# A change to a kernel

A Trainium2 kernel in raw Bass. Each change is traced through the code before it is run; then its result is given, and at the end why.

## The inputs

From the reference program:

~~~python
D_MODEL = 1024
BATCH = 1
SEQ = 256
DEPTH = 2
MLA_HEADS = 6
MLA_NOPE = 64
MLA_ROPE = 32
MLA_V = 64
MLA_Q_RANK = 256
MLA_KV_RANK = 128
ATTN_Q_BLOCK = 128
RET_HEADS = 5
RET_DK = 64
RET_DV = 64
RET_CHUNK = 128
MOBA_HEADS = 5
MOBA_DH = 64
MOBA_BLOCK = 256
MOBA_TOPK = 3
MOBA_Q_CHUNK = 64
ROPE_THETA = 10000.0
LN_EPS = 1e-5
RMS_EPS = 1e-6
D_FF = 2816
N_EXPERTS = 8
TOP_K = 2
D_FF_EXPERT = 3584
DN_ALPHA = (2 * DEPTH) ** 0.25
DN_BETA = (8 * DEPTH) ** -0.25
W_MLA_OUT = MLA_HEADS * MLA_V
W_RET_OUT = RET_HEADS * RET_DV
W_MOBA_OUT = MOBA_HEADS * MOBA_DH
MIX_WIDTH = W_MLA_OUT + W_RET_OUT + W_MOBA_OUT
IN_SIZES = (MLA_Q_RANK, MLA_KV_RANK, MLA_ROPE,
            RET_HEADS * RET_DK, RET_HEADS * RET_DK, RET_HEADS * RET_DV, RET_HEADS * RET_DV,
            MOBA_HEADS * MOBA_DH, MOBA_HEADS * MOBA_DH, MOBA_HEADS * MOBA_DH)
D_IN = sum(IN_SIZES)
N_DENSE = (DEPTH + 1) // 2
N_MOE = DEPTH // 2
DEPTH_2 = 1
N_MEM = 256
D_MIX = D_MODEL
D_SGU = D_MIX // 2
def setup_inputs(seed=0):
    out = dict(first_inputs(seed))
    for name, value in second_inputs(seed + 1).items():
        if name != "x":
            out[name + "_2"] = value
    return out
def setup_inputs(seed=0):
    import zlib
    import numpy as np
    out = dict(_drawn_inputs(seed))
    spreads = {}
    factors = {'q_norm_g': 8.0,
     'kv_norm_g': 4.52,
     'beta_mla': 5.297,
     'beta_moba': 7.538,
     'ffn1_norm_2': 6.266,
     'mix_norm_2': 3.067,
     'sgu_ln_g_2': 8.0,
     'sgu_ln_b_2': 8.0,
     'out_norm_a_2': 5.529,
     'out_norm_b_2': 5.196,
     'cross_norm_2': 8.0,
     'mem_norm_2': 8.0,
     'ffn2_norm_2': 8.0,
     'final_norm_2': 2.755}
    for name, (base, spread) in spreads.items():
        noise = np.random.default_rng([zlib.crc32(name.encode()), seed]).standard_normal(out[name].shape)
        drawn = base * np.exp(spread * noise) if base else spread * noise
        out[name] = __import__('jax').numpy.asarray(drawn.astype(out[name].dtype))
    for name, factor in factors.items():
        out[name] = (out[name] * factor).astype(out[name].dtype)
    return out
~~~

## The kernel

This version passes the check below. Parts that the changes do not touch are left out, as marked.

~~~python
from contextlib import ExitStack
from math import lcm
import numpy as np
import concourse.bass as bass
from concourse import mybir
ALU = mybir.AluOpType
ACT = mybir.ActivationFunctionType
F32 = mybir.dt.float32
F32R = mybir.dt.float32r
I32 = mybir.dt.int32
AX = mybir.AxisListType.X
P = 128
T = 2
S = T * P
D = 1024
KD = D // P
CW = 2048
RAW = 6
SPLIT = 3
LEAD = SPLIT - 1
FU = 256
UNROLL = lcm(RAW, SPLIT, 3) // 3
LB = 3 * UNROLL
DEPTH = 2
ALPHA = (2 * DEPTH) ** 0.25
# ... lines 26 to 37 left out
D_FF, D_FFE, NE = 2816, 3584, 8
U_FF = D_FF // FU
U_E = D_FFE // FU
U_MOE = NE * U_E
# ... lines 42 to 63 left out
MLA_SQUARES_AT, SUMS_AT, GATES_AT, NORM_AT = 11, 12, 15, 16
MIX_TURNS = ((0, 2, 4), (2, 3, 5), (3, 5, 0), (5, 7, 1), (7, 8, 2))
# ... lines 66 to 72 stand in the diff
DIL_STEPS = DIL_H + 3
WK_BANKS, WQ_BANKS, WIDE_BANKS = (5, 6, 4, 5), (6, 7, 0, 1), (6, 7, 0, 1)
SUMS_OUT2 = (6, 0, 7, 1)
MEM_BANKS, TURN_BANKS = (4, 5, 6, 4), (2, 3, 4, 5)
# ... lines 77 to 86 left out
COLS = {}
# ... lines 88 to 90 left out
    COLS[_name] = _n
    _n += _w
NCOL = _n
# ... lines 94 to 104 left out
AT, WIDTH = {}, []
for _name, _ws in STREAM:
    AT[_name] = len(WIDTH)
# ... lines 108 to 112 left out
def _by_layer(*parts, skip=()):
    return [(f"{n}{l}", c) for l in LAYERS for n, c in parts if f"{n}{l}" not in skip]
# ... lines 115 to 130 stand in the diff
    "ev": _by_layer(("uq", 4)) + [("wk", 4), ("wq", 4)],
    "resid": [(n, 4) for n in ("o0", "f0", "o1", "f1", "f2", "out2", "xo", "f3")],
# ... lines 133 to 153 left out
class Chunk:
    def __init__(self, base, it=0):
        self.raw = base % RAW
        self.split = base % SPLIT
        self.width = WIDTH[base]
        self.base = base
        self.n = base + LB * it
        self.landed = 16 * (base // RAW + 1) + (16 * (LB // RAW)) * it
# ... lines 162 to 168 left out
def program(nc, stream, x_in, mem_in, pos_in, consts, route_in, cols_in, rows_in, ws_in, blank_in, out):
    with ExitStack() as ctx:
# ... lines 171 to 173 left out
        def sem(name):
            if name not in sems:
                sems[name] = ctx.enter_context(nc.semaphore(name))
            return sems[name]
        def at(stage, kind, count):
            if stage == "f1" and kind in UNIT_KINDS:
                return sem(f"f1_{kind}"), count
            return sem(kind), count + before(stage, kind)
        def unit_sem(stage, kind):
            return sem(f"f1_{kind}" if stage == "f1" else kind)
# ... lines 184 to 196 left out
        x = sb("resid", [P, T, D])
        r = sb("r", [P, T, D])
        xth = sb("xth", [P, KD, S], F32R)
        xtl = sb("xtl", [P, KD, S], F32R)
# ... lines 201 to 209 left out
        bc = sb("bc", [P, 2, D])
        cst = sb("cst", [P, CONST_W])
        cols = sb("cols", [P, NCOL])
        bn = sb("bn", [P, 2, 6])
        mv = sb("mv", [P, T, 2])
# ... lines 215 to 218 left out
        sd = sb("sd", [P, 4])
        rstd = sb("rstd", [P, 4])
        gs = sb("gs", [P, 4, 16])
        eps = sb("eps", [P, 2])
# ... lines 223 to 233 left out
        ps = [ctx.enter_context(nc.psum_tensor(f"ps{b}", [P, 512], F32)) for b in range(8)]
# ... lines 235 to 237 left out
        ident = const("ident")
# ... lines 239 to 243 left out
        yrow = hflat[:, 0:2 * T * D].rearrange("p (t c n) -> p t c n", t=T, c=2)
        a = 2 * T * D
        route = hflat[:, a:a + 4 * P].rearrange("p (n s) -> p n s", n=4)
        earlier, ones, slots = (route[:, n, :] for n in range(3))
# ... lines 248 to 250 left out
        spread = qc[:, :, :, :].rearrange("p t h d -> p (t h d)")[:, 0:S]
# ... lines 252 to 269 left out
        used = sem("used")
        def f32(ap):
            return ap.bitcast(F32)
# ... lines 273 to 306 left out
            pool.dma_start(ident, consts[:, CONST_AT["ident"][0]:CONST_AT["ident"][1]]).then_inc(sem("ident_in"), 16)
            pool.dma_start(cols[:, :], cols_in).then_inc(sem("cols_in"), 16)
            pool.wait_ge(*at("emb", "x", 1))
            pool.dma_start(cst[:, 0:CONST_AT["ident"][0]], consts[:, 0:CONST_AT["ident"][0]]).then_inc(sem("const_in"), 16)
            pool.dma_start(posi[:, :], pos_in).then_inc(sem("pos_in"), 16)
            chained = [0]
            def link(ins):
                chained[0] += 1
                ins.then_inc(sem("pool_chain"), 1)
                pool.wait_ge(sem("pool_chain"), chained[0])
# ... lines 317 to 345 left out
                    pool.wait_ge(sem("e_oa"), e + 2)
                    pool.wait_ge(sem("e_od"), e + 2)
                    pool.dma_start(sum_rows[e * P:(e + 1) * P, :], r[:, e % 2, :]).then_inc(sem("y_out"), 16)
                    pool.wait_ge(sem("y_out"), 16 * (e + 1))
                    pool.sem_inc(sem("y_kept"), 1)
                pool.sem_inc(sem("y_kept"), 2)
# ... lines 352 to 408 left out
                pool.wait_ge(sem("final"), t + 1)
# ... lines 410 to 412 left out
        def _(pe):
# ... lines 414 to 419 left out
            def split_done(stage, k):
                if stage in SPREAD:
                    pe.wait_ge(*at(stage, "xt", k + 1))
                else:
                    pe.wait_ge(*at(stage, "xt", (k // 2 + 1) * dict(RAISED["xt"])[stage] // (KD // 2)))
            def transpose_spread(stage, src, banks, ready):
                for t in range(T):
                    pe.wait_ge(*ready(t))
                    for b in range(4):
                        for k in (b, b + 4):
                            m = pe.transpose(ps[banks[b]][:, (k // 4) * S + t * P:(k // 4) * S + (t + 1) * P],
                                             src[:, t, k * P:(k + 1) * P], ident)
                        if t == T - 1:
                            m.then_inc(sem("tr"), 1)
            def transpose_x(stage, src, kn=KD, banks=(0, 1, 2, 3), ready=None):
                for t in range(T):
                    pe.wait_ge(*(ready(t) if ready else at(stage, "x", t + 1)))
                    for k in range(kn):
                        m = pe.transpose(ps[banks[k // 2]][:, (k % 2) * S + t * P:(k % 2) * S + (t + 1) * P],
                                         src[:, t, k * P:(k + 1) * P], ident)
                        if t == T - 1 and (k % 2 == 1 or k == kn - 1):
                            m.then_inc(sem("tr"), 1)
            def turn_tile(stage, t):
                pe.wait_ge(*at(stage, "x", t + 1))
                for k in range(KD):
# ... lines 445 to 452 stand in the diff
                    if g == 1 and course:
                        course()
                    per = kn // chunks
                    for j in range(chunks):
                        c = Chunk(n)
# ... lines 458 to 474 left out
            def turned_part(name, w, banks, ready, free):
# ... lines 476 to 491 left out
                if q == 3:
                    m.then_inc(used, 1)
            def ffn(name, units, ready=None):
# ... lines 495 to 501 stand in the diff
                            wh = whi[:, c.split, :].rearrange("p (k n) -> p k n", k=4)
                            wl = wlo[:, c.split, :].rearrange("p (k n) -> p k n", k=4)
                            for k in range(4):
                                kk = 4 * j + k
                                tile_split(ready, t, kk)
                                m = mm3(ps[t][:, :], xth[:, kk, t * P:(t + 1) * P], xtl[:, kk, t * P:(t + 1) * P],
                                        wh[:, k, :], wl[:, k, :], start=(kk == 0), stop=(kk == 7))
                            if t == T - 1:
                                m.then_inc(used, 1)
# ... lines 511 to 523 left out
                def down(c, u, first, last, tiles=range(T)):
# ... lines 525 to 548 left out
                def unit(u, base, it, first):
                    gate_up(Chunk(base, it), Chunk(base + 1, it))
                    down(Chunk(base + 2, it), u - 1, first, False)
                    turn(u)
                def second_unit(a, b, c):
                    for j, w in enumerate((a, b)):
# ... lines 555 to 564 left out
                        m.then_inc(used, 1)
                    down(c, 0, True, False)
                    turn(1)
                def turn_part(u, t):
                    pe.wait_ge(*at(name, "hu", 2 * u + 1 + t))
                    for k in range(2):
                        m = pe.transpose(ps[2 + t][:, k * P:(k + 1) * P], hs[:, t, k * P:(k + 1) * P], ident)
                    m.then_inc(unit_sem(name, "ut"), 1)
                def last_unit(u, base):
                    gate_up(Chunk(base), Chunk(base + 1))
# ... lines 575 to 581 stand in the diff
                second_unit(*(Chunk(first_chunk + 2 + n) for n in range(3)))
                loops = (units - 3) // UNROLL
                with pe.Fori(0, loops) as it:
                    for j in range(UNROLL):
                        unit(it * UNROLL + 2 + j, first_chunk + 5 + 3 * j, it, False)
# ... lines 587 to 590 left out
            def experts():
# ... lines 592 to 604 left out
                def gate_up(q, a, b):
                    for j, c in enumerate((a, b)):
# ... lines 607 to 609 left out
                        for k in range(4):
                            kk = 4 * j + k
# ... lines 612 to 618 stand in the diff
                    wl = wlo[:, c.split, :].rearrange("p (k n) -> p k n", k=2)
                    for n in range(2):
# ... lines 621 to 626 stand in the diff
                    for k in range(2):
                        m = pe.transpose(ps[1][:, k * P:(k + 1) * P], hs[:, 0, k * P:(k + 1) * P], ident)
                    m.then_inc(sem("e_ut"), 1)
                def turn_gates():
                    pe.wait_ge(sem("rt_gated"), 1)
                    pe.wait_ge(sem("e_gx"), 2)
# ... lines 633 to 644 stand in the diff
                    gate_up(q, Chunk(base, rounds), Chunk(base + 1, rounds))
                    if j in GATHER_AT and e is not None:
                        if j == GATHER_AT[0] and isinstance(e, int) and e == 0:
                            pe.wait_ge(sem("rt_spread"), 1)
                        turn_rows(e + 1, GATHER_AT.index(j))
                    if j == 1 and not (isinstance(u, int) and u == 1):
                        pe.wait_ge(sem("e_oa"), e)
                        pe.wait_ge(sem("e_od"), e)
                    if not (isinstance(u, int) and u == 0):
                        down(Chunk(base + 2, rounds), u - 1, 1 - q if j == 0 else q, j == 1, j == 0)
                    turn(u)
# ... lines 656 to 677 left out
                expert(0, 0, 0)
# ... lines 679 to 688 stand in the diff
                if t == 0:
# ... lines 690 to 703 left out
                if t == 1:
                    m.then_inc(used, 1)
            def dilated_step(i):
# ... lines 707 to 733 left out
                def outputs(n):
                    pt = probt[:, n % 2, :]
                    pe.wait_ge(*at("dil", "pt", n + 1))
                    if n >= 2:
                        pe.wait_ge(*at("dil", "o", n - 1))
                    col = C_PAIR2 + W_PAIR2 * (n // 2) + 2 * P + HD * (n % 2)
                    v = [h[:, t, col:col + HD] for t in range(T)]
                    o = ps[B_O + n % 2]
                    pe.matmul(o[:, 0:HD], pt[:, 0:P], v[0], start=True, stop=True)
                    pe.matmul(o[:, HD:2 * HD], pt[:, P:2 * P], v[0], start=True, stop=False)
                    pe.matmul(o[:, HD:2 * HD], pt[:, 2 * P:3 * P], v[1], start=False, stop=True).then_inc(sem("od"), 1)
# ... lines 745 to 757 left out
                m.then_inc(sem("tr"), 1)
# ... lines 759 to 797 left out
            def mixer(l, xt_stage):
# ... lines 799 to 899 left out
                def outputs(i):
                    kind, n = WORK[i]
                    pt = probt[:, i % 2, :]
                    pe.wait_ge(*at(hd, "pt", i + 1))
                    if i >= 2:
                        pe.wait_ge(*at(hd, "o", i - 1))
                    if kind == "mla":
                        v = [vc[:, t, n, :] for t in range(T)]
                    else:
                        p, s = PAIR_OF[WORK[i]]
                        v = [h[:, t, pair_columns(p, 2, s, 1)] for t in range(T)]
                    o = ps[B_O + i % 2]
                    pe.matmul(o[:, 0:HD], pt[:, 0:P], v[0], start=True, stop=True)
                    pe.matmul(o[:, HD:2 * HD], pt[:, P:2 * P], v[0], start=True, stop=False)
                    pe.matmul(o[:, HD:2 * HD], pt[:, 2 * P:3 * P], v[1], start=False, stop=True).then_inc(sem("od"), 1)
# ... lines 915 to 934 left out
                    m.then_inc(sem("tr"), 1)
# ... lines 936 to 986 left out
                first = AT[f"o{l}"] + 2
# ... lines 988 to 1008 left out
            for l in range(DEPTH):
                mixer(l, xt_stage)
                if l == 1:
# ... lines 1012 to 1020 left out
                    m.then_inc(used, 1)
# ... lines 1022 to 1035 left out
                with pe.If(overfull == 0):
                    experts()
# ... lines 1038 to 1044 stand in the diff
                for n, (j, t) in enumerate(((0, 0), (0, 1), (1, 0), (1, 1))):
                    in2_part(g, j, t)
# ... lines 1047 to 1093 left out
        def _(act):
            cursor = [0]
            chained = [0]
            def link(ins):
                chained[0] += 1
                ins.then_inc(sem("act_chain"), 1)
                act.wait_ge(sem("act_chain"), chained[0])
# ... lines 1101 to 1105 left out
            def advance(upto):
                while cursor[0] <= min(upto, NCHUNK - 1):
                    hi(Chunk(cursor[0]))
                    cursor[0] += 1
            def split_x(stage, gain=None, kn=KD, dst=xth, banks=(0, 1, 2, 3)):
                if stage in SPREAD:
                    for k in range(KD):
# ... lines 1113 to 1115 left out
                        act.activation(xth[:, k, :], ps[banks[k % 4]][:, (k // 4) * S:(k // 4 + 1) * S], ACT.Copy,
                                       scale=cols[:, gain + k:gain + k + 1]).then_inc(sem("xh"), 1)
                    return
                for b in range((kn + 1) // 2):
                    act.wait_ge(*at(stage, "tr", b + 1))
                    ks = range(2 * b, min(2 * b + 2, kn))
                    if gain is None:
                        act.activation(dst[:, 2 * b:2 * b + 2, :], ps[banks[b]][:, :].rearrange("p (k s) -> p k s", k=2),
                                       ACT.Copy).then_inc(sem("xh"), 1)
                        continue
                    for k in ks:
                        act.activation(dst[:, k, :], ps[banks[b]][:, (k % 2) * S:(k % 2 + 1) * S], ACT.Copy,
                                       scale=cols[:, gain + k:gain + k + 1]).then_inc(sem("xh"), 1)
            def ln_roots(stage, ready):
                act.wait_ge(*ready)
                link(act.activation(x[:, 1, :], r[:, 1, :], ACT.Copy, accum_out=ss[:, 0:1]))
                link(act.activation(ss[:, 1:2], ss[:, 0:1], ACT.Copy, scale=-1.0 / D))
                act.wait_ge(*at(stage, "mv", 1))
                act.activation(sd[:, 0:1], mv[:, 0, 1:2], ACT.Sqrt, bias=eps[:, 0:1]).then_inc(sem("sd"), 1)
                link(act.activation(x[:, 1, :], r[:, 1, :], ACT.Square, bias=ss[:, 1:2], accum_out=ss[:, 2:3]))
                act.activation(sd[:, 1:2], ss[:, 2:3], ACT.Sqrt, bias=eps[:, 0:1], scale=1.0 / D).then_inc(sem("sd"), 1)
            def split_tile(stage, t):
                for b in range(2):
# ... lines 1139 to 1144 stand in the diff
                act.activation(sd[:, 0:1], mv[:, 0, 1:2], ACT.Sqrt, bias=eps[:, 0:1]).then_inc(sem("sd"), 1)
                advance(upto)
                split_tile(stage, 0)
                act.wait_ge(*ready)
# ... lines 1149 to 1151 left out
                act.activation(sd[:, 1:2], ss[:, 2:3], ACT.Sqrt, bias=eps[:, 0:1], scale=1.0 / D).then_inc(sem("sd"), 1)
                split_tile(stage, 1)
            def rms_roots(stage, tile_ready, junk, src):
                for t in range(T):
# ... lines 1156 to 1158 left out
                    act.activation(sd[:, t:t + 1], ss[:, t:t + 1], ACT.Sqrt, bias=eps[:, 1:2], scale=1.0 / D).then_inc(
                        sem("sd"), 1)
# ... lines 1161 to 1168 left out
            def ffn(name, units, scaled=None, aside=None):
                first_chunk = AT[name]
                def unit(u, base, it, chunks, banks=(0, 1), last=False):
# ... lines 1172 to 1176 left out
                    for t in range(T):
                        act.activation(sg[:, t, :], ps[banks[t]][:, 0:FU], ACT.Silu,
                                       scale=rstd[:, t:t + 1] if scaled else 1.0).then_inc(unit_sem(name, "sg"), 1)
# ... lines 1180 to 1204 left out
            def experts():
# ... lines 1206 to 1210 left out
                def outputs(e, q, done):
                    act.wait_ge(sem("y_kept"), e + 1)
                    act.wait_ge(*done)
                    act.activation(r[:, q, 0:512], ps[2 + 4 * q][:, :], ACT.Copy).then_inc(sem("e_oa"), 1)
                def unit(e, q, j, base, rounds, u, chunks=3):
                    n = base + LEAD
                    for i in range(chunks - 1):
                        hi(Chunk(n + i, rounds))
                    act.wait_ge(used, base + LB * rounds + 2)
                    act.activation(sg[:, 0, :], ps[0][:, 0:FU], ACT.Silu).then_inc(sem("e_sg"), 1)
                    if j in GATHER_AT and e is not None:
                        g = GATHER_AT.index(j)
                        gathered(1 - q, g, 2 * (e + 1) + g + 1)
                    hi(Chunk(n + chunks - 1, rounds))
                    act.wait_ge(sem("e_ut"), u + 1)
                    act.activation(hth[:, 0:2, 0:P], ps[1][:, 0:2 * P].rearrange("p (k s) -> p k s", k=2), ACT.Copy).then_inc(
                        sem("e_hh"), 1)
                    if j == 0 and chunks == 3:
                        outputs(e - 1, 1 - q, (used, base + LB * rounds + 3))
                def expert(e, q, rounds, last=False):
                    base = first_chunk - 1
                    ahead = None if last else e
                    if isinstance(e, int) and e == 0:
                        unit(e, q, 0, first_chunk, 0, 0, chunks=2)
                        act.wait_ge(sem("rt_turned"), 1)
                        act.activation(spread, ps[4][:, 0:S], ACT.Copy).then_inc(sem("rt_spread"), 1)
# ... lines 1237 to 1247 left out
                act.sem_inc(sem("e_oa"), 1)
                for g in range(2):
                    gathered(0, g, g + 1)
                advance(first_chunk + LEAD - 1)
                expert(0, 0, 0)
# ... lines 1253 to 1260 stand in the diff
                               accum_out=rsum[:, n, 0:1])
                act.activation(prob[:, n % 2, P:3 * P], prob[:, n % 2, P:3 * P], ACT.Exp, bias=nmax[:, n, 1:2], scale=-1.0,
                               accum_out=rsum[:, n, 1:2]).then_inc(sem("p"), 1)
            def evac_in2(g, t):
                act.wait_ge(*group_done("in2", g, t))
                act.activation(h[:, t, IN2_AT[g]:IN2_AT[g] + IN2_WIDTHS[g]], ps[in_bank(g, t)][:, 0:IN2_WIDTHS[g]],
                               ACT.Gelu if g < 2 else ACT.Copy, scale=rstd[:, t:t + 1]).then_inc(sem(f"ev{t}"), 1)
            def evac_turned(name, dst, b, banks):
                act.wait_ge(*bank_done(name, b))
                act.activation(dst[:, 2 * b:2 * b + 2, :], ps[banks[b]][:, :].rearrange("p (k s) -> p k s", k=2),
                               ACT.Copy).then_inc(sem("ev"), 1)
# ... lines 1272 to 1285 left out
            def mixer(l):
# ... lines 1287 to 1296 left out
                def split_mix(part):
                    a, b, bank = MIX_TURNS[part]
                    act.wait_ge(*at(f"mix{l}", "tr", part + 1))
                    for k in range(a, b):
                        act.activation(xth[:, k, :], ps[bank][:, (k - a) * S:(k - a + 1) * S], ACT.Copy,
                                       scale=cols[:, COLS[f"mix{l}"] + k:COLS[f"mix{l}"] + k + 1]).then_inc(sem("xh"), 1)
                def step(i):
# ... lines 1304 to 1315 left out
                    if i == GATES_AT:
                        act.wait_ge(*at(st, "ev0", IN_GROUPS))
                        act.wait_ge(*at(st, "ev1", IN_GROUPS))
                        act.activation(h[:, :, 0:RET_H * HD], h[:, :, C_RG:C_RG + RET_H * HD], ACT.Tanh,
                                       scale=0.5).then_inc(sem(f"gate{l}"), 1)
# ... lines 1321 to 1358 left out
            ln_roots("emb", (sem("x_in1"), 16))
# ... lines 1360 to 1362 left out
            for l in range(DEPTH):
                mixer(l)
                advance(AT[f"o{l}"] + 5)
                ln_by_tile(f"ln1_{l}", at(f"o{l}", "resid", 4), AT[f"o{l}"] + 6)
                if l == 1:
                    advance(AT["router"] + LEAD)
                    act.wait_ge(sem("rt_max"), 1)
                    for t in range(T):
                        act.activation(lg[:, 1, t, :], lg[:, 0, t, :], ACT.Exp, bias=small[:, 0, t:t + 1]).then_inc(
# ... lines 1372 to 1374 left out
                else:
# ... lines 1376 to 1380 left out
                    with act.Else():
# ... lines 1382 to 1392 stand in the diff
                act.wait_ge(sem("angle"), 1)
                act.activation(rot[:, 4], rot[:, 2], ACT.Sin).then_inc(sem("sines"), 1)
                act.activation(rot[:, 5], rot[:, 2], ACT.Sin, scale=0.5).then_inc(sem("sines"), 1)
                act.wait_ge(sem("mem_in"), 16)
# ... lines 1397 to 1403 stand in the diff
            squares_of_x("nmix", lambda t: at("f2", "resid", 2 * t + 2))
            advance(AT["in2"] + 3)
            act.wait_ge(*at("nmix", "rs", 1))
# ... lines 1407 to 1412 left out
            for b in range(2):
                act.activation(wst[:, 4 * b:4 * b + 4, :], ps[b][:, :].rearrange("p (g j) -> p g j", g=4),
                               ACT.Copy).then_inc(sem("ws_t"), 1)
# ... lines 1416 to 1441 left out
            last = AT["wq"] + 3
            for b in range(2):
                evac_turned("wq", qt, b, WQ_BANKS)
            for i in range(X_H):
# ... lines 1446 to 1448 left out
                for t in range(T):
                    m = act.activation(prob[:, i % 2, t * S:(t + 1) * S], ps[2 + i % 2][:, t * S:(t + 1) * S], ACT.Exp,
                                       bias=nmax[:, i, t:t + 1], scale=rstd[:, t:t + 1], accum_out=rsum[:, i, t:t + 1])
# ... lines 1452 to 1462 left out
        def _(dve):
            cursor = [0]
            chained = [0]
            def link(ins):
                chained[0] += 1
                ins.then_inc(sem("dve_chain"), 1)
                dve.wait_ge(sem("dve_chain"), chained[0])
            def lo(c):
                dve.wait_ge(hi_done, c.n + 1)
                dve.tensor_tensor(wlo[:, c.split, 0:c.width], raw[:, c.raw, 0:c.width], f32(whi[:, c.split, 0:c.width]),
                                  ALU.subtract).then_inc(lo_done, 1)
            def advance(upto):
                while cursor[0] <= min(upto, NCHUNK - 1):
                    lo(Chunk(cursor[0]))
                    cursor[0] += 1
            def split_x(stage, gain=None, kn=KD, dsth=xth, dstl=xtl, banks=(0, 1, 2, 3)):
# ... lines 1479 to 1483 left out
                                                 op0=ALU.mult, op1=ALU.subtract).then_inc(sem("xt"), 1)
# ... lines 1485 to 1489 left out
                                          f32(dsth[:, 2 * b:2 * b + 2, :]), ALU.subtract).then_inc(sem("xt"), 1)
# ... lines 1491 to 1498 left out
                            m.then_inc(sem("xt"), 1)
# ... lines 1500 to 1504 left out
                                      f32(xth[:, 4 * b:4 * b + 4, cut]), ALU.subtract).then_inc(sem("xt"), 1)
            def layer_norm(stage, row, tile, upto=0):
# ... lines 1507 to 1511 left out
                dve.bn_aggr(mv[:, 0, :], bn[:, :, :].rearrange("p a s -> p (a s)")).then_inc(sem("mv"), 1)
# ... lines 1513 to 1532 left out
            def sums(stage, dst, a, b, t, banks=(4, 5, 6, 7)):
                for n in range(2):
                    cut = slice(512 * n, 512 * n + 512)
                    p = ps[banks[2 * t + n]][:, :]
                    if b == 1.0:
                        m = dve.scalar_tensor_tensor(out=dst[:, t, cut], in0=x[:, t, cut], scalar=float(a), in1=p,
                                                     op0=ALU.mult, op1=ALU.add)
                    else:
                        m = dve.scalar_tensor_tensor(out=dst[:, t, cut], in0=p, scalar=float(b), in1=x[:, t, cut],
                                                     op0=ALU.mult, op1=ALU.add)
                    m.then_inc(sem("resid"), 1)
                dve.wait_ge(*at(stage, "resid", 2 * t + 2))
# ... lines 1545 to 1558 left out
            def ffn(name, units, gated=False, scaled=None, aside=None):
                first_chunk = AT[name]
                def unit(u, base, it, chunks, pair, banks=(0, 1), last=False):
# ... lines 1562 to 1578 left out
                    if last:
                        for t in range(T):
                            dve.wait_ge(*at(name, "hh", u + 1 + t))
                            dve.tensor_tensor(htl[:, 0:2, t * P:(t + 1) * P], ps[2 + t][:, 0:S].rearrange("p (k s) -> p k s", k=2),
                                              f32(hth[:, 0:2, t * P:(t + 1) * P]), ALU.subtract).then_inc(unit_sem(name, "ht"), 1)
                        return
                    dve.wait_ge(*at(name, "hh", u + 1))
                    dve.tensor_tensor(htl[:, 0:2, :], ps[2][:, :].rearrange("p (k s) -> p k s", k=2),
                                      f32(hth[:, 0:2, :]), ALU.subtract).then_inc(unit_sem(name, "ht"), 1)
# ... lines 1588 to 1595 left out
                with dve.Fori(0, loops) as it:
                    for j in range(UNROLL):
                        unit(it * UNROLL + 2 + j, first_chunk + 5 + 3 * j, it, 3, it * (UNROLL // 2) + 1 + j // 2)
# ... lines 1599 to 1604 stand in the diff
                    dve.wait_ge(sem("e_gh"), n)
                    cut = slice(q * P, (q + 1) * P)
                    dve.tensor_tensor(xtl[:, 4 * g:4 * g + 4, cut], ps[4 + g][:, :].rearrange("p (k s) -> p k s", k=4),
                                      f32(xth[:, 4 * g:4 * g + 4, cut]), ALU.subtract).then_inc(sem("e_gx"), 1)
                def outputs(e, q, done):
# ... lines 1610 to 1620 stand in the diff
                    dve.wait_ge(sem("e_sg"), u + 1)
                    dve.tensor_tensor(hs[:, 0, :], sg[:, 0, :], ps[0][:, FU:2 * FU], ALU.mult).then_inc(sem("e_h"), 1)
# ... lines 1623 to 1632 stand in the diff
                    base = first_chunk - 1
                    ahead = None if last else e
                    if isinstance(e, int) and e == 0:
                        unit(e, q, 0, first_chunk, 0, 0, chunks=2)
                    else:
                        unit(e, q, 0, base, rounds, U_E * e)
                    unit(e, q, 1, base + 3, rounds, U_E * e + 1)
                    for lo_u, hi_u in ((2, 6), (6, 10), (10, U_E)):
                        if lo_u == 6:
                            for j in range(lo_u, hi_u):
# ... lines 1643 to 1648 stand in the diff
                                unit(None, q, -1, base + 3 * j, rounds + it, U_E * e + j + it * 2)
                for t in range(T):
                    m = dve.tensor_scalar(onehot[:, t], slots, lg[:, 6, t, 0:1], None, ALU.is_equal)
                m.then_inc(sem("rt_one"), 1)
                dve.sem_inc(sem("e_od"), 1)
# ... lines 1654 to 1661 left out
                expert(0, 0, 0)
# ... lines 1663 to 1677 stand in the diff
                link(dve.tensor_tensor(row1, lg[:, 6], first_row.unsqueeze(1).to_broadcast([P, T, NE]), ALU.add))
                link(dve.scalar_tensor_tensor(out=row1, in0=row1, scalar=1.0, in1=lg[:, 3], op0=ALU.add, op1=ALU.mult))
                dve.tensor_reduce(later, row1, AX, ALU.max)
                link(dve.tensor_reduce(both, row1, AX, ALU.add))
# ... lines 1682 to 1805 left out
                                                 in1=f32(xth[:, k, :]), op0=ALU.mult, op1=ALU.subtract).then_inc(sem("xt"), 1)
# ... lines 1807 to 1889 left out
            layer_norm("emb", 0, lambda t: dve.wait_ge(sem(f"x_in{t}"), 16))
# ... lines 1891 to 1894 left out
            for l in range(DEPTH):
                mixer(l)
                advance(AT[f"o{l}"] + 5)
# ... lines 1898 to 1903 stand in the diff
                    dve.wait_ge(used, AT["router"] + 1)
# ... lines 1905 to 1940 left out
                    with dve.Else():
                        dve.sem_inc(sem("e_od"), NE + 1)
# ... lines 1943 to 1963 stand in the diff
                dve.wait_ge(sem("pos_in"), 16)
# ... lines 1965 to 1983 left out
            residual("f2", (used, AT["f2"] + 3 * U_FF), 0.5, (sem("first_tile_f2"), 1))
# ... lines 1985 to 2023 left out
            last = AT["wq"] + 3
# ... lines 2025 to 2061 left out
                                         op0=ALU.mult, op1=ALU.mult).then_inc(sem("final"), 1)
# ... lines 2063 to 2115 left out
        first_chunk = AT[name]
# ... lines 2117 to 2125 left out
    first = np.cumsum([0, 256, 128, 32] + [320] * 7)
# ... lines 2127 to 2202 left out
~~~

## The check

Each version is built for the chip and then run in the instruction-level simulator with its race detector on. The run must end, and the outputs must be finite and agree with the reference within bounds. A version can fail by a data race, a semaphore race, a deadlock, NaN or inf, wrong values, a read of memory that it has not written, or a refusal by the build. The simulator fills memory that was never written with NaN and refuses most reads of bytes that still belong to an earlier tile. The race detector takes semaphore waits and drains, with what follows from them, as order. Queue order serves between TensorE's matmuls and transposes, except in the row-tile case below; on another engine it does not order a compute instruction's write after an earlier compute instruction's read, whatever the distance. It also counts as data races, when nothing orders them, two engines on one PSUM bank and 32-partition quadrant, reads included; two matmuls from different row tiles of one tiling mode into one bank and quadrant; and two Pool instructions in which different Q7 cores both read or both write the same 16 partitions, the cores being counted from each operand's start partition. A wait on an engine's compute instruction covers its earlier compute instructions. Most reads of SBUF or PSUM bytes last written under another tensor's name are refused, padding included.

## Change 1, to the kernel above

~~~diff
--- before.py
+++ after.py
@@ -66,7 +66,7 @@
 B_TQ, B_S, B_TP, B_O = 7, 0, 1, 2
 BY_TILE = ("ln1_0", "ln2_0", "ln1_1")
 X_TURNS = ((2, 3), (6, 7))
-SPREAD = ("n1", "nmix", "mix2", "ncross", "n2")
+SPREAD = ("nmix", "mix2", "ncross", "n2")
 C_PAIR2, W_PAIR2 = 1024, 384
 IN2_WIDTHS = [512, 512] + [W_PAIR2] * (DIL_H // 2)
 IN2_AT = [sum(IN2_WIDTHS[:g]) for g in range(len(IN2_WIDTHS))]
@@ -115,16 +115,16 @@
 _ffns = [("f0", U_FF), ("f2", U_FF), ("f3", U_FF)]
 RAISED = {
     "tr": [("emb", 4)] + _by_layer(("lat", 2), ("mix", 5), ("ln1_", 4), ("ln2_", 4), skip=("ln2_1",))
-    + [(n, 4) for n in ("n1", "nmix", "nmem", "mix2", "ncross", "xo", "n2")],
+    + [("n1", 4 * T)] + [(n, 4) for n in ("nmix", "nmem", "mix2", "ncross", "xo", "n2")],
     "xh": [("emb", 4)] + _by_layer(("lat", 3), ("mix", KD), ("ln1_", 4), ("ln2_", 4), skip=("ln2_1",))
-    + [(n, 4 if n == "xo" else KD) for n in ("n1", "nmix", "nmem", "mix2", "ncross", "xo", "n2")],
+    + [(n, {"xo": 4, "n1": T * KD}.get(n, KD)) for n in ("n1", "nmix", "nmem", "mix2", "ncross", "xo", "n2")],
     "xt": [("emb", 4)] + _by_layer(("lat", 2), ("mix", KD), ("ln1_", 4), ("ln2_", 4), skip=("ln2_1",))
-    + [(n, 4 if n == "xo" else KD) for n in ("n1", "nmix", "nmem", "mix2", "ncross", "xo", "n2")],
+    + [(n, {"xo": 4, "n1": T * KD}.get(n, KD)) for n in ("n1", "nmix", "nmem", "mix2", "ncross", "xo", "n2")],
     "sd": [("emb", T)] + _by_layer(("ln1_", T), ("ln2_", T))
     + [("fin", T)],
     "x": [("emb", T)] + _by_layer(("lat", T), ("mix", 5), ("ln1_", T), ("ln2_", T))
     + [(n, T) for n in ("mix2", "xo")],
-    "mv": [("emb", 1)] + _by_layer(("ln1_", 1), ("ln2_", 1)),
+    "mv": [("emb", 1)] + _by_layer(("ln1_", 1), ("ln2_", 1), skip=("ln2_1",)) + [("ln2_1", T)],
     "pj": _by_layer(("in", 6), ("o", 3)) + [("in2", 6), ("wk", 2), ("wv", 2), ("out2", 2), ("wq", 2), ("xo", 2)],
     "ev0": _by_layer(("in", 6)) + [("in2", 6), ("wv", 2)],
     "ev1": _by_layer(("in", 6)) + [("in2", 6), ("wv", 2)],
@@ -445,8 +445,15 @@
                     m = pe.transpose(ps[X_TURNS[t][k // 4]][:, (k % 4) * P:(k % 4 + 1) * P], x[:, t, k * P:(k + 1) * P], ident)
                     if k % 4 == 3:
                         m.then_inc(sem("tr"), 1)
+            def turn_last(t):
+                pe.wait_ge(*at("ln2_1", "x", t + 1))
+                for b in range(4):
+                    for k in (b, b + 4):
+                        m = pe.transpose(ps[TURN_BANKS[b]][:, (k // 4) * S + t * P:(k // 4) * S + (t + 1) * P],
+                                         x[:, t, k * P:(k + 1) * P], ident)
+                    m.then_inc(sem("tr"), 1)
             def tile_split(stage, t, k):
-                pe.wait_ge(*at(stage, "xt", 2 * t + k // 4 + 1))
+                pe.wait_ge(*at(stage, "xt", KD * t + k + 1 if stage == "n1" else 2 * t + k // 4 + 1))
             def project(name, stage, ah, al, groups, kn, bank, ready, free, course=None):
                 n = AT[name]
                 for g, (width, chunks) in enumerate(groups):
@@ -495,7 +502,10 @@
                 first_chunk = AT[name]
                 def first_by_tile(a, b):
                     for t in range(T):
-                        turn_tile(ready, t)
+                        if ready == "n1":
+                            turn_last(t)
+                        else:
+                            turn_tile(ready, t)
                         for j, c in enumerate((a, b)):
                             if t == 0:
                                 chunk(c)
@@ -575,7 +585,7 @@
                     for t in range(T):
                         down(Chunk(base + 2), u - 1, False, False, (t,))
                         turn_part(u, t)
-                if ready in BY_TILE:
+                if ready in BY_TILE or ready == "n1":
                     first_by_tile(Chunk(first_chunk), Chunk(first_chunk + 1))
                 else:
                     gate_up(Chunk(first_chunk), Chunk(first_chunk + 1), ready)
@@ -612,7 +622,7 @@
                             m = mm3(ps[0][:, :], xth[:, kk, q * P:(q + 1) * P], xtl[:, kk, q * P:(q + 1) * P],
                                     wh[:, k, :], wl[:, k, :], start=(kk == 0), stop=(kk == 7))
                         m.then_inc(used, 1)
-                def down(c, u, q, first, last):
+                def down(c, u, q, first, last, final=False):
                     chunk(c)
                     pe.wait_ge(sem("e_ht"), u + 1)
                     wh = whi[:, c.split, :].rearrange("p (k n) -> p k n", k=2)
@@ -621,6 +631,8 @@
                         for k in range(2):
                             m = mm3(ps[2 + 4 * q + n][:, :], hth[:, k, 0:P], htl[:, k, 0:P], wh[:, k, n * 512:(n + 1) * 512],
                                     wl[:, k, n * 512:(n + 1) * 512], start=first and k == 0, stop=last and k == 1)
+                        if final and n == 0:
+                            m.then_inc(sem("e_first_half"), 1)
                     m.then_inc(used, 1)
                 def turn(u):
                     pe.wait_ge(sem("e_h"), u + 1)
@@ -633,12 +645,10 @@
                     for t in range(T):
                         m = pe.transpose(ps[4][:, t * P:(t + 1) * P], gated[:, t], ident)
                     m.then_inc(sem("rt_turned"), 1)
-                def scatter_last():
+                def scatter_last(n):
                     for t in range(T):
-                        for n in range(2):
-                            m = pe.matmul(ps[(4, 2)[t] + n][:, :], spread[:, t * P:(t + 1) * P], r[:, 1, n * 512:(n + 1) * 512],
-                                          start=True, stop=True)
-                        m.then_inc(sem("e_sc"), 1)
+                        pe.matmul(ps[4 + 2 * t + n][:, :], spread[:, t * P:(t + 1) * P], r[:, 1, n * 512:(n + 1) * 512],
+                                  start=True, stop=True).then_inc(sem("e_sc"), 1)
                 def unit(e, q, j, base, rounds, u):
                     if j == 0 and not (isinstance(u, int) and u == 0):
                         pe.wait_ge(sem("e_gx"), 2 * (e + 1))
@@ -679,10 +689,10 @@
                 for e in range(1, NE - 1):
                     expert(e, e % 2, e * ROUNDS_E)
                 expert(NE - 1, 1, (NE - 1) * ROUNDS_E, last=True)
-                down(Chunk(first_chunk + 3 * U_MOE - 1), U_MOE - 1, 1, False, True)
-                pe.wait_ge(sem("e_oa"), NE + 1)
-                pe.wait_ge(sem("e_od"), NE + 1)
-                scatter_last()
+                down(Chunk(first_chunk + 3 * U_MOE - 1), U_MOE - 1, 1, False, True, final=True)
+                for n in range(2):
+                    pe.wait_ge(sem("e_oa"), NE + 1 + n)
+                    scatter_last(n)
             def in2_part(g, j, t):
                 c = Chunk(AT["in2"] + 2 * g + j)
                 width = IN2_WIDTHS[g]
@@ -1038,7 +1048,6 @@
                 with pe.Else():
                     pe.sem_inc(sem("e_ga"), 2 * NE)
                     ffn("f1", U_MOE)
-            transpose_spread("n1", x, TURN_BANKS, lambda t: at("ln2_1", "x", t + 1))
             ffn("f2", U_FF, "n1")
             transpose_spread("nmix", x, (0, 1, 2, 3), lambda t: at("f2", "resid", 2 * t + 2))
             for g in range(len(IN2_WIDTHS)):
@@ -1139,6 +1148,17 @@
                     act.wait_ge(*at(stage, "tr", 2 * t + b + 1))
                     act.activation(xth[:, 4 * b:4 * b + 4, t * P:(t + 1) * P],
                                    ps[X_TURNS[t][b]][:, :].rearrange("p (k s) -> p k s", k=4), ACT.Copy).then_inc(sem("xh"), 1)
+            def last_norm():
+                act.activation(sd[:, 3:4], eps[:, 0:1], ACT.Sqrt)
+                for t in range(T):
+                    act.wait_ge(*at("ln2_1", "mv", t + 1))
+                    act.activation(sd[:, t:t + 1], mv[:, t, 1:2], ACT.Sqrt, bias=eps[:, 0:1]).then_inc(sem("sd"), 1)
+                    for k in range(KD):
+                        act.wait_ge(*at("n1", "tr", 4 * t + k % 4 + 1))
+                        if k >= 4:
+                            act.wait_ge(*at("n1", "xt", KD * t + k - 3))
+                        act.activation(xth[:, k, t * P:(t + 1) * P],
+                                       ps[TURN_BANKS[k % 4]][:, (k // 4) * S + t * P:(k // 4) * S + (t + 1) * P], ACT.Copy, scale=cols[:, COLS["ffn1"] + k:COLS["ffn1"] + k + 1]).then_inc(sem("xh"), 1)
             def ln_by_tile(stage, ready, upto=0):
                 act.activation(sd[:, 3:4], eps[:, 0:1], ACT.Sqrt)
                 act.wait_ge(*at(stage, "mv", 1))
@@ -1253,8 +1273,12 @@
                 for e in range(1, NE - 1):
                     expert(e, e % 2, e * ROUNDS_E)
                 expert(NE - 1, 1, (NE - 1) * ROUNDS_E, last=True)
-                outputs(NE - 1, 1, (used, first_chunk + 3 * U_MOE))
                 cursor[0] = first_chunk + 3 * U_MOE - 1 + LEAD
+                advance(AT["f2"] + LEAD - 1)
+                act.wait_ge(sem("y_kept"), NE)
+                for n, done in ((0, (sem("e_first_half"), 1)), (1, (used, first_chunk + 3 * U_MOE))):
+                    act.wait_ge(*done)
+                    act.activation(r[:, 1, n * 512:(n + 1) * 512], ps[6 + n][:, :], ACT.Copy).then_inc(sem("e_oa"), 1)
             def softmax(stage, n, count):
                 act.wait_ge(*at(stage, "mx", count))
                 act.activation(prob[:, n % 2, 0:P], prob[:, n % 2, 0:P], ACT.Exp, bias=nmax[:, n, 0:1], scale=-1.0,
@@ -1382,11 +1406,12 @@
                         act.sem_inc(sem("e_oa"), NE + 1)
                         cursor[0] = n
                         ffn("f1", U_MOE)
+                        advance(AT["f2"] + LEAD - 1)
                 if l == 0:
                     advance(in_chunk(1, 1))
                     ln_by_tile("ln2_0", at("f0", "resid", 4))
                 else:
-                    ln_roots("ln2_1", at("f1", "resid", 4))
+                    last_norm()
             def rms_of_x(stage, before):
                 rms_roots(stage, lambda t: at(before, "resid", 2 * t + 2), r, x)
             def angles_and_memory():
@@ -1397,7 +1422,6 @@
                 for t in range(T):
                     m = act.activation(r[:, t, :], bc[:, t, :], ACT.Square, accum_out=ss[:, 2 + t:3 + t])
                 m.then_inc(sem("sq"), 1)
-            split_x("n1", COLS["ffn1"], banks=TURN_BANKS)
             squares_of_x("n1", lambda t: at("ln2_1", "x", t + 1))
             ffn("f2", U_FF, "n1", angles_and_memory)
             split_x("nmix", COLS["in2"])
@@ -1599,6 +1623,43 @@
                 for u in range(2 + loops * UNROLL, units):
                     unit(u, first_chunk + 3 * u - 1, 0, 3, u // 2, last=u == units - 1)
                 cursor[0] = first_chunk + 3 * units - 1 + LEAD
+            def normalize(t):
+                dve.wait_ge(*at("ln2_1", "mv", t + 1))
+                link(dve.scalar_tensor_tensor(out=r[:, t, :], in0=r[:, t, :], scalar=mv[:, t, 0:1], in1=bc[:, 0, :],
+                                              op0=ALU.subtract, op1=ALU.mult))
+                dve.wait_ge(*at("ln2_1", "sd", t + 1))
+                link(dve.reciprocal(rstd[:, t:t + 1], sd[:, t:t + 1]))
+                dve.scalar_tensor_tensor(out=x[:, t, :], in0=r[:, t, :], scalar=rstd[:, t:t + 1], in1=bc[:, 1, :],
+                                         op0=ALU.mult, op1=ALU.add).then_inc(sem("x"), 1)
+            def half_stats(t, n):
+                dve.wait_ge(*at("f1", "resid", 2 * t + n + 1))
+                return dve.bn_stats(bn[:, n, :], r[:, t, 512 * n:512 * n + 512])
+            def gather_stats(t):
+                dve.bn_aggr(mv[:, t, :], bn[:, :, :].rearrange("p a s -> p (a s)")).then_inc(sem("mv"), 1)
+            def first_of_last_norm(half_sum):
+                for n in range(2):
+                    half_sum(0, n)
+                    m = half_stats(0, n)
+                link(m)
+                gather_stats(0)
+                dve.wait_ge(sem("rows8"), 16)
+                normalize(0)
+                for n in range(2):
+                    half_sum(1, n)
+            def second_of_last_norm():
+                for n in range(2):
+                    m = half_stats(1, n)
+                link(m)
+                gather_stats(1)
+                normalize(1)
+            def split_last(t):
+                for k in range(KD):
+                    dve.wait_ge(*at("n1", "xh", KD * t + k + 1))
+                    cut = slice(t * P, (t + 1) * P)
+                    gain = COLS["ffn1"] + k
+                    dve.scalar_tensor_tensor(out=xtl[:, k, cut], in0=ps[TURN_BANKS[k % 4]][:, (k // 4) * S + t * P:(k // 4) * S + (t + 1) * P],
+                                             scalar=cols[:, gain:gain + 1], in1=f32(xth[:, k, cut]), op0=ALU.mult,
+                                             op1=ALU.subtract).then_inc(sem("xt"), 1)
             def experts():
                 first_chunk = AT["f1"]
                 def gathered(q, g, n):
@@ -1610,11 +1671,16 @@
                     dve.wait_ge(sem("y_kept"), e + 1)
                     dve.wait_ge(*done)
                     dve.tensor_copy(r[:, q, 512:D], ps[3 + 4 * q][:, :]).then_inc(sem("e_od"), 1)
+                def scattered(t, n):
+                    dve.wait_ge(sem("e_sc"), 2 * n + t + 1)
+                    cut = slice(512 * n, 512 * n + 512)
+                    dve.tensor_tensor(r[:, t, cut], yrow[:, t, 0, cut], ps[4 + 2 * t + n][:, :], ALU.add).then_inc(
+                        sem("resid"), 1)
                 def add_mixed(t):
                     dve.wait_ge(sem("y_mixed"), t + 1)
                     dve.scalar_tensor_tensor(out=yrow[:, t, 0, :], in0=x[:, t, :], scalar=float(ALPHA), in1=yrow[:, t, 0, :],
                                              op0=ALU.mult, op1=ALU.add).then_inc(sem("y_sum"), 1)
-                def unit(e, q, j, base, rounds, u, chunks=3):
+                def unit(e, q, j, base, rounds, u, chunks=3, final=False):
                     n = base + LEAD
                     for i in range(chunks - 1):
                         lo(Chunk(n + i, rounds))
@@ -1623,10 +1689,13 @@
                     if j in GATHER_AT and e is not None:
                         g = GATHER_AT.index(j)
                         gathered(1 - q, g, 2 * (e + 1) + g + 1)
-                    lo(Chunk(n + chunks - 1, rounds))
+                    if not final:
+                        lo(Chunk(n + chunks - 1, rounds))
                     dve.wait_ge(sem("e_hh"), u + 1)
                     dve.tensor_tensor(htl[:, 0:2, 0:P], ps[1][:, 0:2 * P].rearrange("p (k s) -> p k s", k=2),
                                       f32(hth[:, 0:2, 0:P]), ALU.subtract).then_inc(sem("e_ht"), 1)
+                    if final:
+                        lo(Chunk(n + chunks - 1, rounds))
                     if j == 0 and chunks == 3:
                         outputs(e - 1, 1 - q, (used, base + LB * rounds + 3))
                 def expert(e, q, rounds, last=False):
@@ -1643,6 +1712,10 @@
                                 unit(ahead, q, j, base + 3 * j, rounds, U_E * e + j)
                                 if last and j >= MIXED_AT:
                                     add_mixed(j - MIXED_AT)
+                            continue
+                        if last and hi_u == U_E:
+                            for j in range(lo_u, hi_u):
+                                unit(None, q, -1, base + 3 * j, rounds, U_E * e + j, final=j == U_E - 1)
                             continue
                         with dve.Fori(0, (hi_u - lo_u) // 2) as it:
                             for j in range(lo_u, lo_u + 2):
@@ -1663,15 +1736,10 @@
                 for e in range(1, NE - 1):
                     expert(e, e % 2, e * ROUNDS_E)
                 expert(NE - 1, 1, (NE - 1) * ROUNDS_E, last=True)
-                outputs(NE - 1, 1, (used, first_chunk + 3 * U_MOE))
                 cursor[0] = first_chunk + 3 * U_MOE - 1 + LEAD
+                advance(AT["f2"] + LEAD - 1)
                 dve.wait_ge(sem("y_sum"), T)
-                for t in range(T):
-                    dve.wait_ge(sem("e_sc"), t + 1)
-                    for n in range(2):
-                        cut = slice(512 * n, 512 * n + 512)
-                        dve.tensor_tensor(r[:, t, cut], yrow[:, t, 0, cut], ps[(4, 2)[t] + n][:, :], ALU.add).then_inc(
-                            sem("resid"), 1)
+                first_of_last_norm(scattered)
             def rows_of_choices():
                 row1, later, both = lg[:, 2], small[:, 5, 0:T], small[:, 6, 0:T]
                 ends = small[:, 7, 0:2 * T].rearrange("p (t c) -> p t c", c=2)
@@ -1898,6 +1966,10 @@
                 def output_sums(t):
                     dve.wait_ge(*(at(f"o{l}", "pj", 2) if t == 0 else (used, AT[f"o{l}"] + 5)))
                     sums(f"o{l}", r, ALPHA, 1.0, t)
+                def dense_sum(t, n):
+                    cut = slice(512 * n, 512 * n + 512)
+                    dve.scalar_tensor_tensor(out=r[:, t, cut], in0=x[:, t, cut], scalar=float(ALPHA), in1=ps[4 + 2 * t + n][:, :],
+                                             op0=ALU.mult, op1=ALU.add).then_inc(sem("resid"), 1)
                 layer_norm(f"ln1_{l}", 2 + 4 * l, output_sums, AT[f"o{l}"] + 6)
                 if l == 1:
                     advance(AT["router"] + LEAD)
@@ -1943,21 +2015,21 @@
                         cursor[0], chained[0] = n, links
                         rows_of_choices()
                         ffn("f1", U_MOE, gated=True)
+                        advance(AT["f2"] + LEAD - 1)
                         dve.wait_ge(used, AT["f1"] + 3 * U_MOE)
-                        for t in range(T):
-                            sums("f1", r, ALPHA, 1.0, t)
+                        first_of_last_norm(dense_sum)
                     assert chained[0] == chained_by_experts
                 else:
                     ffn("f0", U_FF)
                     advance(in_chunk(1, 1))
                 def ffn_sums(t):
-                    if l == 1:
-                        dve.wait_ge(*at("f1", "resid", 2 * t + 2))
-                        return
                     dve.wait_ge(*((sem("first_tile_f0"), 1) if t == 0 else (used, AT["f0"] + 3 * U_FF)))
                     sums("f0", r, ALPHA, 1.0, t)
-                layer_norm(f"ln2_{l}", 4 + 4 * l, ffn_sums)
-            split_x("n1", COLS["ffn1"], banks=TURN_BANKS)
+                if l == 0:
+                    layer_norm("ln2_0", 4, ffn_sums)
+            split_last(0)
+            second_of_last_norm()
+            split_last(1)
             ang, turns, red = rot[:, 0], rot[:, 1], rot[:, 2]
             cosr, sinr = rot[:, 3], rot[:, 4]
             def angles_and_gating():
~~~

### Trace

1. The hunks in order.
- `SPREAD` loses "n1".
- `RAISED`: n1 "tr" becomes 8, n1 "xh" and "xt" become 16, ln2_1 "mv" becomes 2.
- PE gains `turn_last` (x[:, t] into banks 2 to 5) and a new n1 count in `tile_split`. `first_by_tile` now serves "n1".
- PE `down` gains `final` with semaphore `e_first_half`. `scatter_last(n)` now writes banks 4+2t+n, the `e_od` wait goes, and `transpose_spread("n1")` goes.
- ACT gains `last_norm`. The end of its `experts` copies both halves of ps[6], ps[7] into r[:, 1]. `advance` is called early in both branches. `ln_roots("ln2_1")` and `split_x("n1")` go.
- DVE gains `normalize`, `half_stats`, `gather_stats`, `first_of_last_norm`, `second_of_last_norm`, `split_last`, `scattered` and `dense_sum`. The last four units of expert 7 are unrolled, with one `lo` moved. `outputs(NE-1)` goes.

2. Last expert's output, q=1: `down` writes bank 6 (n=0), then bank 7. `e_first_half` sits on the last matmul for bank 6, so ACT reads 6 while PE writes 7, which are different banks. ACT reads 7 after `used >= first_chunk + 3*U_MOE`. `e_oa` starts with 1 and gains one for each of experts 0 to 6, giving 8. The two copies make 9 and 10, and `e_oa >= NE + 1 + n` asks for 9, then 10. The counts agree.

3. Does losing the `e_od` wait uncover something? It had covered DVE's copy out of bank 7 for expert 7, which ACT now makes. DVE's read of bank 3 for expert 6 must still precede PE's next write there. That write is `turn_last`, behind `at("ln2_1", "x", 1)`, which DVE increments later than the read. Bank 7's older read (expert 5) falls under `pe.wait_ge(sem("e_od"), e)` at j == 1: 7 = 1 + six outputs. The pool waits `e_od >= e + 2`, which is 8 for expert 6 and is still reached. The loop bound over e is left out, but expert 7's rows feed `scatter_last` directly.

4. Scatter: n=0 writes banks 4, 6 and n=1 writes 5, 7. Bank 6 was read by ACT before `e_oa` 9, bank 7 before 10. Banks 4, 5 were last read by the gather splits, behind `e_gx`. `e_sc` runs (n,t) = (0,0) 1, (0,1) 2, (1,0) 3, (1,1) 4, matching `2 * n + t + 1`. DVE's calls go (0,0), (0,1), (1,0), (1,1), waiting 1, 3, 2, 4. While PE writes 5 or 7, DVE reads only a finished bank.

5. Does `scattered` overwrite r that PE or a DMA still reads? r[:, 1, 0:512] is overwritten by (1,0), after DVE has passed `e_sc` 3, so both n=0 matmuls are over. r[:, 1, 512:] is overwritten after 4. r[:, 0] was read by the pool's DMA of expert 6. The mixed rows gathered under `y_mixed` must include that expert, and `add_mixed` waits on it before. The pool's gather lines are left out, and that wait is unchanged. ACT's write of r[:, 1, 512:] is behind `y_kept >= NE`, as its other half was.

6. DVE statistics. `half_sum` increments "resid" in the order 1, 2, 3, 4 and `half_stats` waits 2t+n+1, so r is complete before each read. `link(m)` covers both `bn_stats` before `bn_aggr`. Tile 1 rewrites bn after `normalize(0)` has waited on "mv" 1, which `bn_aggr` carries. In `normalize`, the in-place r follows that wait, each of the next two is linked, and x is written last. In the dense branch x[:, 0] is read by `dense_sum`; the "resid" waits order the later write of x[:, 0] after that read. The Vector engine page warns that queue order alone does not make a read after write safe; each such pair here has a wait.

7. Chain counts in the two branches: `first_of_last_norm` makes 3 links (one for stats, two in `normalize(0)`) under both If and Else, so `assert chained[0] == chained_by_experts` keeps its balance. `rows8` is waited in both; row 4 + 4*1 = 8 is the old argument's number.

8. Early chunks: LEAD = 2. Cursor AT[f2]+1 with `advance(AT["f2"] + 1)` splits one chunk. Its slot, modulo 3, was held by AT[f2]-2, the down chunk in PE's last unit, issued before the final `down`. No wait points forward. This chunk is needed, since `first_by_tile` takes a and b at t == 0 before `turn_last(1)`. Both branches supply it on ACT and DVE.

9. Unrolled units, j = 10 to 13, rounds = 49. The loop form gave Chunk(base+3j, rounds+it) for j = 10, 11. LB is 6, and 3*2 per trip equals 6, so n agrees. The last unit has base AT[f2]-4 by count and splits AT[f2]-2 and AT[f2]-1 first. The moved `lo` is for AT[f2], which the final `down` does not need. The order of `lo_done` is unchanged.

10. By-tile handshake, t=0. x reaches 1, and PE transposes k = 0,4 into bank 2 (columns 0 and 256), then banks 3, 4, 5. Banks 4, 5 were read by DVE as tile 0's sums before x; DVE then reads only 6 and 7 for tile 1. ACT k=0 waits "tr" 1, and k=3 waits 4. DVE k waits "xh" k+1.

11. Could ACT at k=4 and DVE at k=0 meet in bank 2? ACT waits "xt" `KD * t + k - 3` = 1, which is DVE's k=0 done; k=7 waits 4, DVE's k=3. At t=1, k=4 waits 9, DVE's first of that tile. DVE's k=4 follows ACT's k=4. No overlap remains.

12. t=1: PE rewrites banks 2 to 5 only after `tile_split("n1", 0, 7)` waited "xt" 8, hence every read of tile 0. DVE goes `split_last(0)`, stats for tile 1, `normalize(1)`, `split_last(1)`. ACT finishes tile 0, waits "mv" 2, then gives "sd" 2. PE's t=0 matmuls need only "xt" 1 to 8 and the two chunks. The circle is open at each point. "tr" ends at 8, "xh" and "xt" at 16, "mv" at 2, "sd" at 2, as listed.

13. xth and xtl are overwritten after "tr", behind PE's expert matmuls. At t=1 they take other columns than PE reads. Both carry the ffn1 gain, so hi plus lo equals gain times x. `squares_of_x` waits x for each tile, and its body is left out; r is free by then, since the x write was r's last reader. mv[:, 1] is written by `bn_aggr` before ACT reads its variance. sd[:, t] was last read in ln1_1, before "mv".

14. f2 afterwards: first sums go to ps[0], ps[1], and later transposes and down sums to banks 2 and 4 to 7. Those were read by `split_last` (PE waited "xt" 16) or as tile 1's sums before x 2.

15. Forecast: no fault is found on the printed lines. The riskiest new access is ACT's second read of a turned bank beside DVE's. It is closed by `act.wait_ge(*at("n1", "xt", KD * t + k - 3))`. What remains is in left-out pool lines (loading of bc). The version should pass.

Verdict before the run: it passes the check (chance of passing: 82 in 100).

### Result

The version passed the check. It also gave the right result on a Trainium2 chip.

## Why change 1 passed

A near version failed with a data race:

~~~text
PsumBankConflict: PSUM bank conflict (core 0): DVE READ(ps2) and the earlier Activation READ(ps2) both use PSUM bank 2, partitions 0-31, and nothing orders them: the earlier instruction is Activation instruction #877 and engine DVE is only synchronized with Activation instructions through #874.
Prior Instruction I-12126 : ACT Activation out=[dt.float32r@xth_set+768:[[2048, 128], [1, 128]]] in=[dt.float32@ps2_set+384:[[512, 128], [1, 128]], 0, dt.float32@cols_set+25:[[78, 128], [1, 1]], 0] func=ActivationFunctionType.Copy  update:S[xh]++1
[cut]
~~~

From that version to this one (the hunks that bear on the fault; 7 others are left out):

~~~diff
--- before.py
+++ after.py
@@ -116,5 +116,5 @@
 RAISED = {
     "tr": [("emb", 4)] + _by_layer(("lat", 2), ("mix", 5), ("ln1_", 4), ("ln2_", 4), skip=("ln2_1",))
-    + [(n, 4) for n in ("n1", "nmix", "nmem", "mix2", "ncross", "xo", "n2")],
+    + [("n1", 4 * T)] + [(n, 4) for n in ("nmix", "nmem", "mix2", "ncross", "xo", "n2")],
     "xh": [("emb", 4)] + _by_layer(("lat", 3), ("mix", KD), ("ln1_", 4), ("ln2_", 4), skip=("ln2_1",))
     + [(n, {"xo": 4, "n1": T * KD}.get(n, KD)) for n in ("n1", "nmix", "nmem", "mix2", "ncross", "xo", "n2")],
@@ -441,9 +441,16 @@
                             m.then_inc(sem("tr"), 1)
             def turn_tile(stage, t):
-                pe.wait_ge(*at("ln2_1" if stage == "n1" else stage, "x", t + 1))
+                pe.wait_ge(*at(stage, "x", t + 1))
                 for k in range(KD):
                     m = pe.transpose(ps[X_TURNS[t][k // 4]][:, (k % 4) * P:(k % 4 + 1) * P], x[:, t, k * P:(k + 1) * P], ident)
                     if k % 4 == 3:
                         m.then_inc(sem("tr"), 1)
+            def turn_last(t):
+                pe.wait_ge(*at("ln2_1", "x", t + 1))
+                for b in range(4):
+                    for k in (b, b + 4):
+                        m = pe.transpose(ps[TURN_BANKS[b]][:, (k // 4) * S + t * P:(k // 4) * S + (t + 1) * P],
+                                         x[:, t, k * P:(k + 1) * P], ident)
+                    m.then_inc(sem("tr"), 1)
             def tile_split(stage, t, k):
                 pe.wait_ge(*at(stage, "xt", KD * t + k + 1 if stage == "n1" else 2 * t + k // 4 + 1))
@@ -496,5 +503,8 @@
                 def first_by_tile(a, b):
                     for t in range(T):
-                        turn_tile(ready, t)
+                        if ready == "n1":
+                            turn_last(t)
+                        else:
+                            turn_tile(ready, t)
                         for j, c in enumerate((a, b)):
                             if t == 0:
@@ -1146,8 +1155,9 @@
                     act.activation(sd[:, t:t + 1], mv[:, t, 1:2], ACT.Sqrt, bias=eps[:, 0:1]).then_inc(sem("sd"), 1)
                     for k in range(KD):
-                        if k % 4 == 0:
-                            act.wait_ge(*at("n1", "tr", 2 * t + k // 4 + 1))
-                        act.activation(xth[:, k, t * P:(t + 1) * P], ps[X_TURNS[t][k // 4]][:, (k % 4) * P:(k % 4 + 1) * P],
-                                       ACT.Copy, scale=cols[:, COLS["ffn1"] + k:COLS["ffn1"] + k + 1]).then_inc(sem("xh"), 1)
+                        act.wait_ge(*at("n1", "tr", 4 * t + k % 4 + 1))
+                        if k >= 4:
+                            act.wait_ge(*at("n1", "xt", KD * t + k - 3))
+                        act.activation(xth[:, k, t * P:(t + 1) * P],
+                                       ps[TURN_BANKS[k % 4]][:, (k // 4) * S + t * P:(k // 4) * S + (t + 1) * P], ACT.Copy, scale=cols[:, COLS["ffn1"] + k:COLS["ffn1"] + k + 1]).then_inc(sem("xh"), 1)
             def ln_by_tile(stage, ready, upto=0):
                 act.activation(sd[:, 3:4], eps[:, 0:1], ACT.Sqrt)
@@ -1633,5 +1658,5 @@
                     cut = slice(t * P, (t + 1) * P)
                     gain = COLS["ffn1"] + k
-                    dve.scalar_tensor_tensor(out=xtl[:, k, cut], in0=ps[X_TURNS[t][k // 4]][:, (k % 4) * P:(k % 4 + 1) * P],
+                    dve.scalar_tensor_tensor(out=xtl[:, k, cut], in0=ps[TURN_BANKS[k % 4]][:, (k // 4) * S + t * P:(k // 4) * S + (t + 1) * P],
                                              scalar=cols[:, gain:gain + 1], in1=f32(xth[:, k, cut]), op0=ALU.mult,
                                              op1=ALU.subtract).then_inc(sem("xt"), 1)
~~~

The tightest place is tile 0 and tile 1 of n1. ACT rounds a turned block to `xth` while DVE takes the remainder from the same PSUM, and two engines' reads of one bank and quadrant must be ordered.

In the near version, four consecutive k shared a bank through `X_TURNS[t][k // 4]`, and ACT went through them with no wait on DVE. The message fits: output offset 768 is k=3, t=0, and input `ps2_set+384` is column 3*128 of bank 2. DVE is synchronized only through #874. Counting the four copies back from #877, #874 is k=0. So the DVE read is likely `split_last`'s k=0, free to run after "xh" 1 while ACT still copies k=1 to 3.

This version gives neighbouring k different banks, `TURN_BANKS[k % 4]`. Before reusing one, ACT takes `act.wait_ge(*at("n1", "xt", KD * t + k - 3))`: k=4 waits for DVE's k=0. DVE's own k waits "xh" `KD * t + k + 1`. PE rewrites the banks for t=1 only after "xt" 8, which `tile_split` waits. The counts follow: "tr" 8, "xh" and "xt" 16.

The deciding rule, reads against reads included, is in the message and on the PSUM page.

The trace in hindsight. The forecast was right. Step 11 decided it, by testing ACT's k=4 against DVE's k=0 in bank 2 and closing it with "xt" 1; the near version's message confirms that this was the live risk.

One step is false, harmlessly. Step 14 says "later transposes and down sums to banks 2 and 4 to 7", but `turn_part` writes `ps[2 + t]`, so bank 3 too; the "xt" 16 wait covers it.

The other recounted numbers hold: `e_oa` 9 and 10, three links, rounds 49.

Step 5 leaned on left-out pool lines for r[:, 0], and step 13 on the unseen body of `squares_of_x`; the pass settles both for the checker.

To carry over. When two engines read the same PSUM blocks in turn, check bank by bank that each engine's reads of a bank are ordered against the other's, as here, where the first engine's next read of a bank waits for the second's previous one: a per-block handshake does not protect neighbouring blocks in the same bank.
